# A change to a kernel

A Trainium2 kernel in raw Bass. Each change is traced through the code before it is run; then its result is given, and at the end why.

## The inputs

From the reference program:

~~~python
D_MODEL = 1024
BATCH = 1
SEQ = 512
DEPTH = 2
N_MIXERS = 2
N_LAYERS_A = (DEPTH + 1) // 2
N_LAYERS_B = DEPTH // 2
MLA_HEADS = 8
QK_NOPE = 128
QK_ROPE = 64
V_DIM = 128
Q_LORA = 384
KV_LORA = 256
ROPE_THETA = 10000.0
SWA_HEADS = 16
SWA_KV_HEADS = 4
SWA_HEAD_DIM = 64
WINDOW = 128
D_FF = 4 * D_MODEL
BLOCK_Q = 128
EPS = 1e-6
DEPTH_2 = 1
HEAD_DIM = 64
HEADS_PER_GROUP = 4
DILATED_GROUPS = ((128, 1), (512, 4), (2048, 16))
N_GROUPS = len(DILATED_GROUPS)
N_ATTN_HEADS = N_GROUPS * HEADS_PER_GROUP
ATTN_WIDTH = N_ATTN_HEADS * HEAD_DIM
ATTN_OUT_WIDTH = HEADS_PER_GROUP * HEAD_DIM
ROT_DIM = HEAD_DIM // 4
ROPE_THETA_2 = 500000.0
BLOCK = 128
POOL_WINDOWS = (2, 4, 8, 16)
POOL_GROUP_WIDTH = 128
POOL_WIDTH = len(POOL_WINDOWS) * POOL_GROUP_WIDTH
N_BRANCHES = 2
IN_WIDTH = 3 * ATTN_WIDTH + POOL_WIDTH + N_BRANCHES * D_MODEL
D_FF_2 = 2816
RMS_EPS = 1e-6
_drawn_inputs = setup_inputs
def setup_inputs(seed=0):
    out = dict(first_inputs(seed))
    for name, value in second_inputs(seed + 1).items():
        if name != "x":
            out[name + "_2"] = value
    return out
def setup_inputs(seed=0):
    import zlib
    import numpy as np
    out = dict(_drawn_inputs(seed))
    spreads = {}
    factors = {'g_mix': 5.706,
     'mla_g_q': 8.0,
     'mla_g_kv': 8.0,
     'swa_b_qkv': 8.0,
     'swa_sinks': 15.22,
     'swa_b_o': 8.0,
     'ffn1_norm_2': 6.457,
     'mix_norm_2': 6.213,
     'pool_scale_2': 18.306,
     'ffn2_norm_2': 25.495,
     'final_norm_2': 7.423}
    for name, (base, spread) in spreads.items():
        noise = np.random.default_rng([zlib.crc32(name.encode()), seed]).standard_normal(out[name].shape)
        drawn = base * np.exp(spread * noise) if base else spread * noise
        out[name] = __import__('jax').numpy.asarray(drawn.astype(out[name].dtype))
    for name, factor in factors.items():
        out[name] = (out[name] * factor).astype(out[name].dtype)
    return out
~~~

## The kernel

This version passes the check below. Parts that the changes do not touch are left out, as marked.

~~~python
import concourse.bass as bass
from concourse import mybir
from contextlib import ExitStack
S = 512
D = 1024
F32 = mybir.dt.float32
F32R = mybir.dt.float32r
I32 = mybir.dt.int32
ALU = mybir.AluOpType
ACT = mybir.ActivationFunctionType
AX = mybir.AxisListType
EPS = 1e-6
# ... lines 13 to 16 left out
FULL = slice(0, 512)
HALF = (slice(0, 256), slice(256, 512))
def flat(w):
    if w is None:
# ... lines 21 to 24 left out
class Queues:
# ... lines 26 to 28 left out
    def _add(self, eng, sem, by, fn, waits):
        tok = None
        if sem is not None:
# ... lines 32 to 35 left out
    def act(self, fn, *waits):
        return self._add("act", "act", 1, fn, waits)
    def dve(self, fn, *waits):
        return self._add("dve", "dve", 1, fn, waits)
    def pe(self, fn, *waits, sig=False):
        return self._add("pe", "pe" if sig else None, 1, fn, waits)
# ... lines 42 to 47 left out
    def play(self, eng, engine, sems):
        seen = {}
        for waits, fn, sem, by in self.q[eng]:
# ... lines 51 to 55 left out
            if sem is not None:
                ins.then_inc(sems[sem], by)
class Ring:
    def __init__(self, n):
        self.ids, self.at, self.rel, self.busy = list(range(n)), 0, [None] * n, set()
# ... lines 61 to 64 left out
    def take(self):
        for _ in self.ids:
            i = self.next()
            self.at += 1
            if i not in self.busy:
                return i
        assert False, "no slot is free"
def bass_two_blocks(nc, A, out):
# ... lines 73 to 75 left out
    with ctx:
        base = -(-nc.sbuf_base // 64) * 64
        at = [base]
        def place(nbytes):
            o = at[0]
            at[0] += nbytes
            return o
        names = [0]
        def sb(shape, dt, offset):
            names[0] += 1
            return nc.alloc_sbuf_tensor_at(f"t{names[0]}", shape, dt, offset=offset)
        o_raw = place(NRAW * 8 * KB)
        o_hi = place(NW * 8 * KB)
        o_lo = place(NW * 8 * KB)
        o_x = place(16 * KB)
        o_h = place(32 * KB)
        AR = place(66 * KB + 512)
        o_tmp = place(NTMP * 2 * KB)
        o_r = place(2 * KB)
        o_ssq = place(2 * KB)
        o_acc = place(4 * KB)
        o_c = place(4 * 512)
# ... lines 98 to 104 stand in the diff
        WLO = [sb([128, 2048], F32R, o_lo + i * 8 * KB) for i in range(NW)]
        X = sb([128, 8, S], F32, o_x)
        HHI = sb([128, 8, S], F32R, o_h)
        HLO = sb([128, 8, S], F32R, o_h + 16 * KB)
        TMP = [sb([128, S], F32, o_tmp + i * 2 * KB) for i in range(NTMP)]
        TMPR = [sb([128, S], F32R, o_tmp + i * 2 * KB) for i in range(NTMP)]
        RT = sb([128, S], F32, o_r)
        SSQ = sb([128, S], F32, o_ssq)
        ACC = sb([128, D], F32, o_acc)
        ACCR = sb([128, D], F32R, o_acc)
        CONST = sb([128, 3, 128], F32, o_c)
        ident, causal, rot = CONST[:, 0, :], CONST[:, 1, :], CONST[:, 2, :]
        ONESR = sb([128, 128], F32R, o_c + 3 * 512)
        ones = ONESR[:, :].bitcast(F32)
        VEC = sb([128, 116], F32, o_v)
# ... lines 120 to 125 stand in the diff
        XIN = sb([128, 4, D], F32, AR)
        V1 = sb([115, 128], F32, AR + 16 * KB)
        V2 = sb([96, 128], F32, AR + 17 * KB)
        V0 = sb([8, 128], F32, AR + 18 * KB)
        SC = sb([128, 8], F32, AR + 19 * KB)
        CC = sb([128, 8], F32, AR + 19 * KB + 64)
        POS = sb([128, S], I32, AR + 20 * KB)
        PA = sb([128, S], F32, AR + 22 * KB)
# ... lines 134 to 139 left out
        t_const = dma("const", CONST[:, 0:3, :], A["k_const"])
# ... lines 141 to 143 left out
        for name, ap, k in (
# ... lines 145 to 153 left out
            ("final_norm", A["final_norm_2"].rearrange("(j p) -> j p", p=128), 8),
# ... lines 155 to 172 left out
        def col(name, j=0, k=1):
            return VEC[:, rows[name] + j:rows[name] + j + k]
        invf = VEC[:, 115:116]
        SILUC = sb([128, 8], F32, o_st + 64 * 4)
        SUMS = sb([128, 8], F32, o_st + 72 * 4)
        b = banks.take()
        t = pe(lambda e, b=b: e.transpose(PS[:, b, 0:8], V0[:, :], ident[0:8, 0:8]), t_c, t_const, sig=True)
        t_e = act(lambda e, b=b: e.activation(SC[:, :], PS[:, b, 0:8], ACT.Exp, scale=-1.0), t)
        t = dve(lambda e: e.tensor_scalar(CC[:, :], SC[:, :], 1.0, None, ALU.add), t_e)
        t = dve(lambda e: e.reciprocal(SC[:, :], CC[:, :]), t)
        t_silu = dve(lambda e, b=b: e.tensor_tensor(SILUC[:, :], PS[:, b, 0:8], SC[:, :], ALU.mult), t)
        banks.rel[b] = [t_e, t_silu]
        t = dve(lambda e: e.memset(TMP[0][:, 0:128], 1.0))
        t_ones = dve(lambda e: e.tensor_copy(ONESR[:, :], TMP[0][:, 0:128]), t)
        tmps.rel[0] = t_ones
# ... lines 188 to 196 left out
        def weight(name, ap, kt, ncol, parts=None):
            plan.append(dict(kind="w", name=name, ap=ap, kt=kt, nc=ncol, parts=parts))
        def ada(l, v, kind="a"):
            w = A["w_ada"][l].rearrange("(k p) n -> p k n", p=128)
            for u in range(4):
                plan.append(dict(kind=kind, l=l, v=v, u=u, kt=2, nc=D,
                                 ap=w[:, 2 * u:2 * u + 2, v * D:(v + 1) * D]))
        def load():
# ... lines 205 to 210 left out
            ap, dst = it["ap"], it["rawv"]
# ... lines 212 to 216 left out
        def take_tmp():
            for _ in range(NTMP):
                i = tmps.take()
                if tmps.rel[i] != "held":
                    break
            rel, tmps.rel[i] = tmps.rel[i], "held"
            assert rel != "held"
            return i, TMP[i], rel
        def begin_mod(l, v, t_acc):
            held = []
            for hf in range(2):
                cs = slice(512 * hf, 512 * hf + 512)
                i, _, rel = take_tmp()
                th = act(lambda e, i=i, cs=cs: e.activation(TMPR[i][:, :], ACC[:, cs], ACT.Copy), t_acc, rel)
                tl = dve(lambda e, i=i, cs=cs: e.tensor_tensor(ACCR[:, cs], ACC[:, cs], TMPR[i][:, :].bitcast(F32),
# ... lines 232 to 234 left out
        def end_mod(l, v, held):
            dst = MOD[:, l, v * 8:v * 8 + 8]
            freed = []
            for hf, (i, cs, th, tl) in enumerate(held):
# ... lines 239 to 241 left out
                t = pe(lambda e, b=b, cs=cs: e.matmul(PS[:, b, :], ONESR[:, :], ACCR[:, cs], start=False, stop=True),
                       tl, sig=True)
# ... lines 244 to 261 left out
        def turn_row(l, v, t_row):
# ... lines 263 to 274 left out
            dst = MOD[:, l, v * 8:v * 8 + 8]
# ... lines 276 to 281 left out
        def split(later=False):
# ... lines 283 to 316 left out
            else:
                i = w_ring.take()
                it["slot"] = i
                width = it.get("wide", it["nc"])
# ... lines 321 to 478 left out
        for _ in range(NRAW):
# ... lines 480 to 488 left out
        def hs(cs):
            return [i for i in range(2) if cs == FULL or cs == HALF[i]]
        def mm3(o, wh, wl, xh, xl, first, last, waits, sig):
            pe(lambda e: e.matmul(o, wh, xh, start=first, stop=False), waits)
            pe(lambda e: e.matmul(o, wh, xl, start=False, stop=False))
            return pe(lambda e: e.matmul(o, wl, xh, start=False, stop=last), sig=sig)
        def linear(name, nunits, outs, xs, evac, swap=False, halves=False, mid=None, frees_h=False, first=None):
            its = []
            parts = HALF if halves else (FULL,)
            for hf, cs in enumerate(parts):
                tiles = [n for n in range(len(outs)) if not (swap and halves) or n // 2 == hf]
                bk = {}
                for n in tiles:
                    bk[n] = banks.take()
                    banks.busy.add(bk[n])
                k0 = 0
                for u in range(nunits):
                    if hf == 0:
                        its.append(use(name, 1 if first and u == 0 else 9))
                        if first and u == 0:
                            first()
# ... lines 510 to 512 left out
                    for n in tiles:
                        c, w = outs[n]
                        o = PS[:, bk[n], 0:w] if swap else PS[:, bk[n], cs]
                        for k in range(it["kt"]):
                            xh, xl, tx = xs(k0 + k, n, cs)
                            wh, wl = it["hi"][:, k, c:c + w], it["lo"][:, k, c:c + w]
                            end = k == it["kt"] - 1
                            waits = [it["ready"], tx, banks.rel[bk[n]] if u == 0 and k == 0 else None]
                            sig = end and (last_unit or n == tiles[-1])
                            first, last = u == 0 and k == 0, last_unit and end
                            if swap:
                                t = mm3(o, xh, xl, wh, wl, first, last, waits, sig)
                            else:
                                t = mm3(o, wh, wl, xh, xl, first, last, waits, sig)
# ... lines 527 to 534 stand in the diff
                        if last_unit and n == tiles[-1] and frees_h:
                            for i in hs(cs):
                                h_rel[i] = t
                    k0 += it["kt"]
                    if hf == len(parts) - 1:
                        done(it, t)
        x_tok = [[None, None] for _ in range(8)]
        h_tok = [[None, None] for _ in range(8)]
        h_rel = [None, None]
        ssq_rel, ssq_t = [None, None], [None, None]
        ssq2_rel, ssq2_t = [None, None], [None, None]
        r_rel = [None, None]
        SSQ2 = sb([128, S], F32, AR + 64 * KB)
        def x_at(j, cs):
            return [x_tok[j][i] for i in hs(cs)]
# ... lines 550 to 556 stand in the diff
                          [rel_t[i] for i in hs(cs)])
                for i in hs(cs):
                    acc_t[i] = new
                return
            i, tm, rel = take_tmp()
            ts = act(lambda e: e.activation(tm[:, cs], src, ACT.Square, scale=scale), t, rel)
            def add():
                new = on(lambda e: e.tensor_tensor(acc[:, cs], acc[:, cs], tm[:, cs], ALU.add), ts,
                          [acc_t[f] for f in hs(cs)])
# ... lines 566 to 591 stand in the diff
                    i, tm, free = take_tmp()
                    t = dve(lambda e, j=j, tm=tm: e.scalar_tensor_tensor(tm[:, cs], X[:, j, cs], gain(j), R[:, cs],
                                                                         ALU.mult, ALU.mult), free, t_r, x_at(j, cs),
                            t_mod)
                    if shift is None:
                        th = act(lambda e, j=j, tm=tm: e.activation(HHI[:, j, cs], tm[:, cs], ACT.Copy), t, after)
                    else:
                        th = act(lambda e, j=j, tm=tm: e.activation(HHI[:, j, cs], tm[:, cs], ACT.Identity,
                                                                    bias=shift(j)), t, after, t_mod)
                    held[j] = (i, tm, t, th)
                    for i in hs(cs):
                        rel[i] = t
                if j > chunks.start:
                    p = j - 1
                    i, tm, t, th = held.pop(p)
                    if shift is None:
                        tl = (pool if p % 2 else dve)(lambda e, p=p, tm=tm: e.tensor_tensor(HLO[:, p, cs], tm[:, cs],
                                                                       HHI[:, p, cs].bitcast(F32), ALU.subtract),
                                 t, th, after)
                    else:
                        tl = dve(lambda e, p=p, tm=tm: e.scalar_tensor_tensor(HLO[:, p, cs], tm[:, cs], shift(p),
                                                                              HHI[:, p, cs].bitcast(F32), ALU.add,
                                                                              ALU.subtract), t, th, after)
                    tmps.rel[i] = [th, tl]
                    for i in hs(cs):
                        h_tok[p][i] = [th, tl]
        def modulation(l, v):
            while not ((l, v) in mod_tok and (l, v + 1) in mod_tok):
                if late:
                    late.pop(0)[1]()
                else:
# ... lines 623 to 644 stand in the diff
            ts = slice(n * 128, n * 128 + 128)
            return HHI[:, k, ts], HLO[:, k, ts], h_tok[k][n // 2]
        def two_parts(hi, lo, src, t, *after):
            th = act(lambda e: e.activation(hi, src, ACT.Copy), t, after)
            tl = dve(lambda e: e.tensor_tensor(lo, src, hi.bitcast(F32), ALU.subtract), t, th, after)
            return [th, tl]
        def add_x(j, o, scale, t, t_scale, cs, stats=True):
            t = dve(lambda e: e.scalar_tensor_tensor(X[:, j, cs], o, scale, X[:, j, cs], ALU.mult, ALU.add),
                    t, x_at(j, cs), t_scale)
            for i in hs(cs):
                x_tok[j][i] = t
            add_up()
# ... lines 657 to 661 left out
        def closing(norm):
            return dict(halves=True, mid={(1, 0, 1): lambda: norm(0)})
        def opening(norm, at=2):
            return dict(halves=True, first=lambda: norm(2), mid={(0, 0, at): lambda: norm(1)})
        def rotated(o, t, cosv, sinv, rotm, t_tab, then, cs=FULL):
            i, tm, rel = take_tmp()
            ta = act(lambda e: e.activation(tm[:, cs], o, ACT.Copy), t, rel)
            def turn():
                b2 = banks.take()
                banks.busy.add(b2)
                tp = pe(lambda e: e.matmul(PS[:, b2, cs], rotm, tm[:, cs], start=True, stop=True), ta, banks.rel[b2],
                        t_tab, sig=True)
                t1 = pool(lambda e: e.tensor_tensor(tm[:, cs], tm[:, cs], cosv, ALU.mult), ta, tp, t_tab)
                t2 = dve(lambda e: e.tensor_tensor(PS[:, b2, cs], PS[:, b2, cs], sinv, ALU.mult), tp, t_tab)
                def finish():
                    t3 = dve(lambda e: e.tensor_tensor(tm[:, cs], tm[:, cs], PS[:, b2, cs], ALU.add), t1, t2)
                    banks.busy.discard(b2)
                    banks.rel[b2] = t3
                    tmps.rel[i] = then(tm[:, cs], t3, cs)
# ... lines 681 to 683 left out
        def stacked(dst, src, e_half, t, *after):
            a, b = slice(64 * e_half, 64 * e_half + 64), slice(64 - 64 * e_half, 128 - 64 * e_half)
            th = act(lambda e: e.activation(dst[a, :], src[a, :], ACT.Copy), t, after)
            tl = dve(lambda e: e.tensor_tensor(dst[b, :], src[a, :], dst[a, :].bitcast(F32), ALU.subtract), t, th,
                     after)
            return [th, tl]
        def doubled(hi, lo, src, e_half, t, *after, both=True):
            a = slice(64 * e_half, 64 * e_half + 64)
            b = slice(64 - 64 * e_half, 128 - 64 * e_half)
            th = act(lambda e: e.activation(hi[a, :], src[a, :], ACT.Copy), t, after)
            out = [th, act(lambda e: e.activation(hi[b, :], src[a, :], ACT.Copy), t, after)]
            for rows in (a, b)[:1 + both]:
                out.append(dve(lambda e, rows=rows: e.tensor_tensor(lo[rows, :], src[a, :], hi[a, :].bitcast(F32),
                                                                    ALU.subtract), t, th, after))
            return out
        def masked_max(P, src, mask, st, t, *waits, first=-3.0e38):
            return dve(lambda e: e.tensor_tensor_reduce(out=P, in0=src, in1=mask, scale=1.0, scalar=first, op0=ALU.add,
                                                        op1=ALU.max, accum_out=st), t, waits)
        for j in range(8):
            b = banks.take()
            for t4 in range(4):
                t = pe(lambda e, j=j, b=b, t4=t4: e.transpose(PS[:, b, t4 * 128:(t4 + 1) * 128],
                                                              XIN[:, t4, j * 128:(j + 1) * 128], ident),
                       t_x, t_const, banks.rel[b] if t4 == 0 else None, sig=(t4 == 3))
            t = act(lambda e, j=j, b=b: e.activation(X[:, j, :], PS[:, b, :], ACT.Copy), t)
            banks.rel[b] = t
            x_tok[j] = [t, t]
            add_up()
            sumsq(j, X[:, j, :], t, on=pool)
            if j % 2:
                split()
        b = banks.take()
        pe(lambda e, b=b: e.transpose(PS[:, b, 0:115], V1[:, :], ident[0:115, 0:115]), t_vec, t_const, banks.rel[b])
        t = pe(lambda e, b=b: e.transpose(PS[:, b, 128:224], V2[:, :], ident[0:96, 0:96]), sig=True)
        t_cols.append(dve(lambda e, b=b: e.tensor_copy(VEC[:, 0:115], PS[:, b, 0:115]), t))
        t_cols.append(dve(lambda e, b=b: e.tensor_copy(MOD[:, :, :].rearrange("p l v -> p (l v)"), PS[:, b, 128:224]), t))
        banks.rel[b] = t_cols[1]
# ... lines 721 to 727 stand in the diff
        C3 = TWO_PI - C1 - C2
        MAGIC = 12582912.0
        t_tab, t_arena = [], []
        def rope_angles():
            t = pool(lambda e: e.tensor_copy(PA[:, :], POS[:, :]), t_vec)
            t_ang = pool(lambda e: e.tensor_scalar(PB[:, :], PA[:, :], invf, None, ALU.mult), t)
            for dst, quarter in ((SIN, 0.0), (COS, 0.25)):
                t = pool(lambda e, quarter=quarter: e.tensor_scalar(PA[:, :], PB[:, :], 1.0 / TWO_PI, quarter, ALU.mult,
                                                                    ALU.add), t_ang)
                t = pool(lambda e: e.tensor_scalar(PC[:, :], PA[:, :], MAGIC, None, ALU.add), t)
                t = pool(lambda e: e.tensor_scalar(PA[:, :], PC[:, :], MAGIC, None, ALU.subtract), t)
                t_n, cur = t, PB
                for c, out in ((C1, PD), (C2, dst), (C3, PD)):
                    t = pool(lambda e, c=c: e.tensor_scalar(PC[:, :], PA[:, :], -c, None, ALU.mult), t)
                    t = pool(lambda e, out=out, cur=cur: e.tensor_tensor(out[:, :], PC[:, :], cur[:, :], ALU.add), t)
                    cur = out
                t = pool(lambda e, quarter=quarter: e.tensor_scalar(PC[:, :], PD[:, :], quarter * TWO_PI, 3.1415925,
                                                                    ALU.add, ALU.min), t)
                t = pool(lambda e, dst=dst: e.tensor_scalar(dst[:, :], PC[:, :], -3.1415925, None, ALU.max), t)
                t_tab.append(t)
        def rope_end():
            angles = list(t_tab)
            t_tab[:] = [act(lambda e, T=T: e.activation(T[:, :], T[:, :], ACT.Sin), angles) for T in (SIN, COS)]
            t_arena.extend(now("pe", "dve", "act", "pool"))
        rope_angles()
        split()
        split()
# ... lines 755 to 761 stand in the diff
        QRS = sb([128, 4, S], F32R, AR + 32 * KB)
        CQH = sb([128, 3, S], F32R, AR + 40 * KB)
        CQL = sb([128, 3, S], F32R, AR + 46 * KB)
        CKH = sb([128, 2, S], F32R, AR + 52 * KB)
        CKL = sb([128, 2, S], F32R, AR + 56 * KB)
        PBUF = [sb([128, 1280], F32, AR + c * KB) for c in (52, 57, 40, 45)]
        PSLOT = [0, 1, 0, 1, 2, 3, 0, 1]
        PT5 = [sb([128, 256], F32, AR + (50 + i) * KB) for i in range(2)]
# ... lines 770 to 772 left out
        def low_rank(n, gain, hi, lo, width, toks):
            held = []
            def evac(m, o, t, cs):
                if cs != HALF[1]:
                    held.append([*take_tmp(), []])
                i, tm, rel, ts = held[m]
                t = act(lambda e: e.activation(tm[:, cs], o, ACT.Copy), t, rel)
                ts.append(t)
# ... lines 781 to 797 stand in the diff
        ck_evac, ck_scale, ck_norm = low_rank(2, lambda j: col("g_kv", j), CKH, CKL, 256, ck_tok)
        linear("dq", 2, list(three), hx, cq_evac, halves=True, mid={(1, 0, 0): rope_end, (1, 0, 2): lambda: cq_scale(0)})
        def kr_then(tm, t, cs):
            kr_tok.extend(two_parts(KRH[:, cs], KRL[:, cs], tm, t, ssq_rel, r_rel))
            return list(kr_tok)
        kr_later = []
        def dkv_evac(n, o, t, cs):
            if n < 2:
                return ck_evac(n, o, t, cs)
            add_up()
            ta = rotated(o, t, COS[:, cs], SIN[:, cs], rot, t_tab, kr_then, cs)
            kr_later.append(later.pop())
# ... lines 810 to 838 left out
        for hb in range(2):
            it = use("ukv")
            for hh in range(4):
                h = 4 * hb + hh
                b = banks.take()
# ... lines 844 to 851 left out
            for t4 in range(4):
                b = banks.take()
                ts = slice(t4 * 128, t4 * 128 + 128)
                o = PS[:, b, :].rearrange("p (h c) -> p h c", c=128)
                for k in range(2):
                    t = mm3(o, CKH[:, k, ts], CKL[:, k, ts], vh[:, k, :, 128:256], vl[:, k, :, 128:256],
                            k == 0, k == 1, [banks.rel[b] if k == 0 else None], k == 1)
                tv = act(lambda e, hb=hb, t4=t4, o=o: e.activation(VV[:, 4 * hb:4 * hb + 4, t4, :], o, ACT.Copy), t,
                         t_arena)
                banks.rel[b] = tv
                vv_tok[(hb, t4)] = tv
            done(it, t)
        MSCALE = 192.0 ** -0.5
        SPOS = {3: (0, 0, 512), 2: (1, 0, 384), 0: (2, 0, 256), 1: (2, 256, 256)}
# ... lines 866 to 872 left out
        def m_scores(h):
# ... lines 874 to 890 left out
            for i in (3, 2, 0, 1):
                bk, c, _ = SPOS[i]
# ... lines 893 to 925 left out
        def m_turn(h):
            P = PBUF[PSLOT[h]]
            tl = {}
            for j in (0, 1, 3, 2):
                bk, c = TPOS[j]
                assert bk not in banks.busy, banks.busy
                for i in range(j, 4):
                    t = pe(lambda e, bk=bk, c=c, i=i, j=j: e.transpose(
                        PS[:, bk, c + (i - j) * 128:c + (i - j) * 128 + 128],
                        P[:, POFF[i] + j * 128:POFF[i] + j * 128 + 128], ident), banks.rel[bk], soft[h][i],
                        sig=(i == 3))
# ... lines 937 to 1039 left out
        def ff(l, norm, closing_norm, extra=None):
            hid_rel[:] = [now("pe", "dve", "act")] * 2
            def up(q):
                for n2 in range(2):
                    def evac(n, o, t, cs, n2=n2):
                        i, tm, rel = take_tmp()
                        ta = act(lambda e: e.activation(tm[:, cs], o, ACT.Relu), t, rel)
                        td = dve(lambda e: e.tensor_tensor(tm[:, cs], tm[:, cs], tm[:, cs], ALU.mult), ta)
# ... lines 1048 to 1077 left out
        QS = sb([128, 16, S], F32R, AR)
# ... lines 1079 to 1092 left out
        def q_evac(half):
            def evac(n, o, t, cs):
                out = []
                for e_half in range(2):
                    h = 8 * half + 2 * n + e_half
                    a, b = slice(64 * e_half, 64 * e_half + 64), slice(64 - 64 * e_half, 128 - 64 * e_half)
                    src, bias, d = o[a, :], col("bq", h)[a, :], QS[:, h, cs]
                    th = act(lambda e, d=d, a=a, src=src, bias=bias: e.activation(d[a, :], src, ACT.Identity, bias=bias),
                             t, t_arena, t_cols)
                    tl = dve(lambda e, d=d, a=a, b=b, src=src, bias=bias: e.scalar_tensor_tensor(
# ... lines 1103 to 1135 left out
        def s_scores(h):
# ... lines 1137 to 1143 left out
            for n in range(4):
# ... lines 1145 to 1149 left out
                t = pe(lambda e, o=o, qs=qs, ks=ks: e.matmul(o, QS[:, h, qs], KL[:, g, ks], start=False, stop=True),
                       sig=True)
# ... lines 1152 to 1162 left out
        def s_exps(h):
            st = ST[:, 16 * (h % 4):16 * (h % 4) + 16]
            t, te = max_tok[h], []
            for n in range(4):
                te.append(act(lambda e, n=n: e.activation(s_block(h, n), s_block(h, n), ACT.Exp,
                                                          bias=st[:, 4 + n:5 + n], scale=0.125, accum_out=st[:, 8 + n:9 + n]), t))
# ... lines 1169 to 1176 left out
        SPAIRS = [(0, 0, 0)] + [(n, w, n - 1 + w) for n in range(1, 4) for w in range(2)]
        def s_turn(h):
            pt2_of[h] = []
            for bk, lo, hi in ((2, 0, 4), (3, 4, 7)):
                for m in range(lo, hi):
                    n, w, _ = SPAIRS[m]
# ... lines 1183 to 1185 left out
                i, tm, rel = take_tmp()
                c = 128 * (hi - lo)
                if lo == 0 or h % 4:
                    t2 = act(lambda e, bk=bk, c=c, tm=tm: e.activation(tm[:, 0:c], PS[:, bk, 0:c], ACT.Copy), t, rel)
                else:
                    t2 = dve(lambda e, bk=bk, c=c, tm=tm: e.tensor_copy(tm[:, 0:c], PS[:, bk, 0:c]), t, rel)
                banks.rel[bk] = t2
                pt2_of[h].append((i, tm, t2))
            sb_rel[h % 4] = t
        def s_values(h):
            g = h // 4
            ob, off = 6 + (h // 2) % 2, 64 * (h % 2)
            for m, (n, w, kb) in enumerate(SPAIRS):
                i, tm, t = pt2_of[h][m // 4]
                tv = pe(lambda e, n=n, m=m, kb=kb, tm=tm, w=w: e.matmul(
                    PS[off:off + 64, ob, 128 * n:128 * n + 128], SV[:, kb, 64 * g:64 * g + 64],
                    tm[:, 128 * (m % 4):128 * (m % 4) + 128], start=(m == 0 or w == 0), stop=(m == 0 or w == 1)),
                    t, banks.rel[ob], sv_tok[kb], sig=(m == 6))
            for i, tm, t in pt2_of[h]:
                tmps.rel[i] = tv
            if h % 2:
                banks.rel[ob] = tv
        def s_out(j):
            ob = 6 + j % 2
            t = banks.rel[ob]
            th = act(lambda e: e.activation(HHI[:, j, :], PS[:, ob, :], ACT.Copy), t, t_h)
# ... lines 1212 to 1215 left out
        for t4 in range(4):
            b = banks.take()
            ts = slice(128 * t4, 128 * t4 + 128)
            for k in range(8):
                it = (ia, ib)[k // 4]
                t = mm3(PS[:, b, 0:256], HHI[:, k, ts], HLO[:, k, ts], it["hi"][:, k % 4, 256:512],
                        it["lo"][:, k % 4, 256:512], k == 0, k == 7, [banks.rel[b] if k == 0 else None], k == 7)
            sv_tok[t4] = dve(lambda e, t4=t4, b=b: e.tensor_tensor(SV[:, t4, :], PS[:, b, 0:256], BV[:, :], ALU.add), t,
# ... lines 1224 to 1237 left out
        for h in range(16):
# ... lines 1239 to 1248 left out
            if h == 13:
                ssq_rel[:] = r_rel[:] = now("dve") * 2
# ... lines 1251 to 1255 left out
        def so_evac(n2):
            return lambda n, o, t, cs: add_x(4 * n2 + n, o, MOD[:, 1, 16 + 4 * n2 + n:17 + 4 * n2 + n], t,
                                             mod_tok[(1, 2)], cs)
        linear("so", 2, list(four), ox, so_evac(0))
        norm = mod_norm(1, 1)
        linear("so", 2, list(four), ox, so_evac(1), frees_h=True, **closing(norm))
        def g_final(j):
            return col("g_final", j)
        def weighted(j, cs, t):
# ... lines 1265 to 1288 stand in the diff
        def glu(norm, closing_norm, between=None):
            hid_rel[:] = [now("pe", "dve", "act")] * 2
            def evac(i_hid, j, b1, b3, t1, t3, cs):
                i, tm, rel = take_tmp()
                ta = act(lambda e: e.activation(tm[:, cs], PS[:, b1, cs], ACT.Silu), t1, rel)
                td = dve(lambda e: e.tensor_tensor(tm[:, cs], tm[:, cs], PS[:, b3, cs], ALU.mult), ta, t3)
                banks.rel[b1], banks.rel[b3] = ta, td
                banks.busy.difference_update((b1, b3))
                tmps.rel[i] = hidden(i_hid, j, tm, td, cs)
            def up(blk):
                for c in range((4, 4, 3)[blk]):
                    parts = HALF if blk == 0 and c == 0 else (FULL,)
                    its = []
                    for hf, cs in enumerate(parts):
                        bk = [banks.take() for _ in range(4)]
                        banks.busy.update(bk)
                        tk = []
                        for w, name in enumerate(("w1", "w3")):
# ... lines 1307 to 1311 left out
                            for n in range(2):
                                b = bk[2 * w + n]
                                for k in range(8):
                                    ws = slice(128 * n, 128 * n + 128)
# ... lines 1316 to 1341 left out
        glu(final_norm, norm, first_norm_of_x)
# ... lines 1343 to 1346 left out
        DV = sb([128, 4, 768], F32, AR + 36 * KB)
# ... lines 1348 to 1375 left out
        def v_evac(c, w):
            def evac(n, o, t, cs):
                tv = act(lambda e: e.activation(DV[:, n, c:c + w], o, ACT.Copy), t, t_arena)
# ... lines 1379 to 1384 left out
        TALL = PS[:, 3:6, :].rearrange("p n k -> p (n k)")
# ... lines 1386 to 1433 left out
        def d_turn(s):
# ... lines 1435 to 1439 left out
            for q in range(-(-n // 4)):
# ... lines 1441 to 1446 left out
                src = TALL[:, 128 * c0:128 * c1]
                if q == 1:
                    t2 = dve(lambda e, tm=tm, w=w, src=src: e.tensor_copy(tm[:, 0:w], src), t, rel)
                else:
                    t2 = act(lambda e, tm=tm, w=w, src=src: e.activation(tm[:, 0:w], src, ACT.Copy), t, rel)
# ... lines 1452 to 1454 left out
        def d_values(s):
# ... lines 1456 to 1460 left out
            for c, (g, kb) in enumerate(bl):
                vc = 64 * (4 * g + j)
                _, tm, t = pt3_of[s][c // 4]
                tv = pe(lambda e, c=c, kb=kb, vc=vc, tm=tm: e.matmul(
# ... lines 1465 to 1482 left out
        PZ = sb([128, 2, 16 + S], F32, AR + 4 * KB)
        DH = sb([128, 4, S], F32R, AR + 9 * KB)
        DL = sb([128, 4, S], F32R, AR + 17 * KB)
        CNT = sb([128, 4, S], F32, AR + 25 * KB)
# ... lines 1487 to 1489 left out
        PZC = [sb([128, S], F32, c) for c in (o_acc, o_acc + 2 * KB, AR + 17 * KB, AR + 19 * KB)]
# ... lines 1491 to 1498 left out
        def pz_pool(n):
            cur = act(lambda e: e.activation(PZ[:, 0, 16:16 + S], PZC[n][:, :], ACT.Copy), pz_tok[n], pz_rel, t_pz)
            for step in range(n + 1):
                w = 1 << step
                src, dst = step % 2, 1 - step % 2
                cur = dve(lambda e, w=w, src=src, dst=dst: e.tensor_tensor(
# ... lines 1505 to 1508 left out
            t1 = pool(lambda e: e.tensor_tensor(tm2[:, :], PZ[:, fin, 16:16 + S], CNT[:, n, :], ALU.mult), cur, t_pz,
                      rel2)
            pz_rel[0] = t1
            t2 = pool(lambda e: e.tensor_tensor(tm2[:, :], tm2[:, :], PZC[n][:, :], ALU.subtract), t1, pz_tok[n])
# ... lines 1513 to 1549 left out
        GA = [sb([128, S], F32, AR + (25 + 2 * n) * KB) for n in range(4)]
# ... lines 1551 to 1553 left out
        def pool_out():
            it = use("pw")
            for g in range(4):
                b = banks.take()
                t = mm3(PS[:, b, :], it["hi"][:, g, :], it["lo"][:, g, :], DH[:, g, :], DL[:, g, :], True, True,
                        [it["ready"], d_tok[g], banks.rel[b]], True)
                i, tm, rel = take_tmp()
                t1 = dve(lambda e, g=g, b=b, tm=tm: e.tensor_scalar(tm[:, :], PS[:, b, :], col("pool_scale", g), None,
                                                                    ALU.mult), t, rel)
                banks.rel[b] = t1
                y_tok[g] = two_parts(YH[:, g, :], YL[:, g, :], tm[:, :], t1, t_att)
                tmps.rel[i] = y_tok[g]
# ... lines 1566 to 1568 left out
        for n2 in range(2):
# ... lines 1570 to 1573 left out
            def ba_evac(n, o, t, cs):
                a_tok[n] = dve(lambda e: e.tensor_tensor(GA[n][:, :], GA[n][:, :], o, ALU.mult), t, g_tok[n])
                return a_tok[n]
            def gp_evac(n, o, t, cs):
                i, tm, rel = take_tmp()
# ... lines 1579 to 1581 left out
            def bp_evac(n, o, t, cs, n2=n2):
                j = 4 * n2 + n
                i, tm, ta = gp[n]
                t1 = dve(lambda e: e.tensor_tensor(tm[:, :], tm[:, :], o, ALU.mult), t, ta)
                t2 = dve(lambda e: e.tensor_tensor(tm[:, :], tm[:, :], GA[n][:, :], ALU.add), t1, a_tok[n])
                ga_rel[n] = t2
                m_tok[j] = two_parts(MH[j][:, :], ML[j][:, :], tm[:, :], t2, t_pool)
                tmps.rel[i] = m_tok[j]
                return t1
# ... lines 1591 to 1597 left out
        ssq_rel[:] = r_rel[:] = h_rel[:] = now("pe") * 2
        def m_x(k, n, cs):
            return MH[k][:, cs], ML[k][:, cs], m_tok[k]
        norm = plain_norm("ffn2_norm")
        for n2 in range(2):
            linear("out", 2, list(four), m_x, lambda n, o, t, cs: add_x(4 * n2 + n, o, 1.0, t, None, cs),
                   **(closing(norm) if n2 else {}))
        OUT = sb([128, 4, D], F32, AR + 32 * KB)
        def last_norm(hf):
# ... lines 1607 to 1617 stand in the diff
                last_norm(1)
            for t4 in (2 * hf, 2 * hf + 1):
                t_o = []
                for jb in range(2):
                    b = banks.take()
                    for jj in range(4):
                        t = pe(lambda e, b=b, t4=t4, jj=jj, j=4 * jb + jj: e.transpose(
                            PS[:, b, jj * 128:jj * 128 + 128], X[:, j, t4 * 128:t4 * 128 + 128], ident),
                            x_tok[4 * jb + jj][hf], banks.rel[b], sig=(jj == 3))
                    dst = OUT[:, t4, 512 * jb:512 * jb + 512]
                    if jb:
                        t = dve(lambda e, b=b, dst=dst: e.tensor_copy(dst, PS[:, b, :]), t, hid_rel[1])
                    else:
                        t = act(lambda e, b=b, dst=dst: e.activation(dst, PS[:, b, :], ACT.Copy), t, hid_rel[1])
# ... lines 1632 to 1638 left out
        def _(e):
# ... lines 1640 to 1642 left out
        def _(e):
            Q.play("act", e, sems)
        @block.vector
        def _(e):
            Q.play("dve", e, sems)
        @block.tensor
        def _(e):
            Q.play("pe", e, sems)
        @block.gpsimd
        def _(e):
# ... lines 1653 to 1658 left out
def shape_constants():
# ... lines 1660 to 1664 left out
    ident = np.eye(128, dtype=f)
# ... lines 1666 to 1676 left out
    BIG = f(1.0e37)
# ... lines 1678 to 1680 left out
    first = np.concatenate([own, np.full((128, 128), BIG, f)], 1)
    dist = np.concatenate([first, pair], 1)
# ... lines 1683 to 1690 left out
    dcos, dsin = np.ones((128, 512), f), np.zeros((128, 512), f)
# ... lines 1692 to 1715 left out
~~~

## The check

Each version is built for the chip and then run in the instruction-level simulator with its race detector on. The run must end, and the outputs must be finite and agree with the reference within bounds. A version can fail by a data race, a semaphore race, a deadlock, NaN or inf, wrong values, a read of memory that it has not written, or a refusal by the build. The simulator fills memory that was never written with NaN and refuses most reads of bytes that still belong to an earlier tile.

## Change 1, to the kernel above

~~~diff
--- before.py
+++ after.py
@@ -98,7 +98,7 @@
         o_v = place(120 * 4)
         o_mod = place(2 * 48 * 4)
         o_gs = place(4 * 8 * 4)
-        o_st = place(80 * 4)
+        o_st = place(96 * 4)
         assert at[0] <= nc.sbuf_usable_end, at[0]
         RAW = [sb([128, 2048], F32, o_raw + i * 8 * KB) for i in range(NRAW)]
         WHI = [sb([128, 2048], F32R, o_hi + i * 8 * KB) for i in range(NW)]
@@ -120,6 +120,7 @@
         MOD = sb([128, 2, 48], F32, o_mod)
         GS = sb([128, 4, 8], F32, o_gs)
         ST = sb([128, 64], F32, o_st)
+        RS = sb([128, 16], F32, o_st + 80 * 4)
         PS = ctx.enter_context(nc.psum_tensor("PS", [128, 8, 512], F32))
         tmps = Ring(NTMP)
         banks = Ring(8)
@@ -527,8 +528,6 @@
                         flush()
                         if last_unit:
                             banks.rel[bk[n]] = evac(n, o, t, cs)
-                            if n == tiles[-1]:
-                                add_up()
                             banks.busy.discard(bk[n])
                         if mid and (hf, u, n) in mid:
                             mid[(hf, u, n)]()
@@ -550,7 +549,7 @@
         adds = []
         def add_up():
             while adds:
-                adds.pop(0)()
+                adds.pop(0)[-1]()
         def sumsq(j, src, t, cs=FULL, acc=SSQ, acc_t=ssq_t, rel_t=ssq_rel, scale=1.0, on=dve):
             if j == 0:
                 new = act(lambda e: e.activation(acc[:, cs], src, ACT.Square, scale=scale), t,
@@ -566,26 +565,60 @@
                 tmps.rel[i] = new
                 for f in hs(cs):
                     acc_t[f] = new
-            adds.append(add)
-        def rsqrt(src, t, n, dst, cs, after):
+            adds.append((acc, cs, tm, i, ts, add))
+        EPSC = RS[:, 8:9]
+        t_eps = dve(lambda e: e.memset(EPSC, EPS))
+        rs_rel = [None, None]
+        def sums(cs, acc, acc_t, rel_t, b, c):
+            mine, hf = None, HALF.index(cs)
+            for entry in [entry for entry in adds if entry[0] is acc]:
+                adds.remove(entry)
+                if entry[1] == cs:
+                    mine = entry
+                else:
+                    entry[-1]()
+            for m in range(2):
+                ts = slice(cs.start + 128 * m, cs.start + 128 * m + 128)
+                o = PS[:, b, c + m:c + m + 1]
+                t = pe(lambda e, o=o, ts=ts: e.matmul(o, acc[:, ts], ones[:, 0:1], start=True, stop=mine is None),
+                       acc_t[hf], t_ones, banks.rel[b], sig=(m == 1))
+                if mine:
+                    t = pe(lambda e, o=o, ts=ts: e.matmul(o, mine[2][:, ts], ones[:, 0:1], start=False, stop=True),
+                           mine[4], sig=(m == 1))
+            if mine:
+                tmps.rel[mine[3]] = t
+            acc_t[hf] = rel_t[hf] = t
+            return t
+        def spread(col0, t, o, *after):
             i, tm, rel = take_tmp()
-            t = dve(lambda e: e.tensor_scalar(tm[:, cs], src, 1.0 / n, EPS, ALU.mult, ALU.add), t, rel)
-            t_read = t
-            t = act(lambda e: e.activation(tm[:, cs], tm[:, cs], ACT.Sqrt), t)
-            t = dve(lambda e: e.reciprocal(dst[:, cs], tm[:, cs]), t, after)
-            tmps.rel[i] = t
-            return t_read, t
-        def rstd(n, cs=FULL):
-            add_up()
+            for m in range(2):
+                td = dve(lambda e, m=m: e.tensor_scalar(tm[:, 128 * m:128 * m + 128], ident,
+                                                        RS[:, col0 + m:col0 + m + 1], None, ALU.mult), t, t_const, rel)
+            t = tmps.rel[i] = pe(lambda e: e.matmul(o, ones, tm[:, 0:256], start=True, stop=True), td, t_ones, after,
+                                 sig=True)
+            return t, td
+        def hold():
             b = banks.take()
-            t = pe(lambda e: e.matmul(PS[:, b, cs], ones, SSQ[:, cs], start=True, stop=True),
-                   [ssq_t[i] for i in hs(cs)], t_ones, banks.rel[b], sig=True)
-            for i in hs(cs):
-                ssq_rel[i] = t
-            banks.rel[b], t = rsqrt(PS[:, b, cs], t, n, RT, cs, [r_rel[i] for i in hs(cs)])
-            return t
-        def normed(cs, gain, shift, t_r, t_mod, R=RT, rel=r_rel, chunks=range(8)):
+            banks.busy.add(b)
+            return dict(R=PS[:, b, :], b=b, rel=[None, None], t=[])
+        def let_go(r):
+            banks.rel[r["b"]] = r["rel"]
+            banks.busy.discard(r["b"])
+        def rstd(n, cs, r=None):
+            hf = HALF.index(cs)
+            r = r or hold()
+            b = banks.take()
+            t = sums(cs, SSQ, ssq_t, ssq_rel, b, 0)
+            v = RS[:, 4 * hf:4 * hf + 2]
+            t = banks.rel[b] = act(lambda e: e.activation(v, PS[:, b, 0:2], ACT.Sqrt, bias=EPSC, scale=1.0 / n), t, t_eps,
+                                   rs_rel[hf])
+            t = dve(lambda e: e.reciprocal(v, v), t)
+            t, rs_rel[hf] = spread(4 * hf, t, r["R"][:, cs], banks.rel[r["b"]])
+            r["t"].append(t)
+            return r
+        def normed(cs, gain, shift, r, t_mod, chunks=range(8)):
             held = {}
+            R, t_r, rel = r["R"], r["t"], r["rel"]
             after = [h_rel[i] for i in hs(cs)]
             for j in range(chunks.start, chunks.stop + 1):
                 if j < chunks.stop:
@@ -623,22 +656,24 @@
                     split()
             return [mod_tok[(l, v)], mod_tok[(l, v + 1)]]
         def in_steps(scale, write):
-            t_r = []
+            rs = []
             def go(step):
                 if step < 2:
-                    t_r.append(scale(step))
-                write(HALF[step % 2], t_r[-1], (range(4), range(8), range(4, 8))[step])
+                    rs.append(scale(step))
+                write(HALF[step % 2], rs[-1], (range(4), range(8), range(4, 8))[step])
+                if step:
+                    let_go(rs[-1])
             return go
         def plain_norm(name):
             return in_steps(lambda hf: rstd(D, HALF[hf]),
-                            lambda cs, t_r, chunks: normed(cs, lambda j: col(name, j), None, t_r, None, chunks=chunks))
+                            lambda cs, r, chunks: normed(cs, lambda j: col(name, j), None, r, None, chunks))
         def mod_norm(l, part):
             v = 3 * part
             t_mod = modulation(l, v)
             return in_steps(lambda hf: rstd(D, HALF[hf]),
-                            lambda cs, t_r, chunks: normed(cs, lambda j: GS[:, 2 * l + part, j:j + 1],
-                                                           lambda j: MOD[:, l, 8 * v + j:8 * v + j + 1], t_r, t_mod,
-                                                           chunks=chunks))
+                            lambda cs, r, chunks: normed(cs, lambda j: GS[:, 2 * l + part, j:j + 1],
+                                                         lambda j: MOD[:, l, 8 * v + j:8 * v + j + 1], r, t_mod,
+                                                         chunks))
         def hx(k, n, cs):
             return HHI[:, k, cs], HLO[:, k, cs], [h_tok[k][i] for i in hs(cs)]
         def hx_tok(k, n, cs):
@@ -721,7 +756,7 @@
         late.pop(0)[1]()
         split()
         split()
-        t_r = rstd(D)
+        first_r = [rstd(D, cs) for cs in HALF]
         settle(True)
         TWO_PI = 6.283185307179586
         C1, C2 = 6.28125, 0.0019350051879882812
@@ -755,7 +790,8 @@
         t_mod = modulation(0, 0)
         for hf in range(2):
             ahead()
-            normed(HALF[hf], lambda j: GS[:, 0, j:j + 1], lambda j: MOD[:, 0, j:j + 1], t_r, t_mod)
+            normed(HALF[hf], lambda j: GS[:, 0, j:j + 1], lambda j: MOD[:, 0, j:j + 1], first_r[hf], t_mod)
+            let_go(first_r[hf])
         VV = sb([128, 8, 4, 128], F32, AR)
         QNH = sb([128, 4, S], F32R, AR + 16 * KB)
         QNL = sb([128, 4, S], F32R, AR + 24 * KB)
@@ -781,17 +817,19 @@
                 add_up()
                 sumsq(m, tm[:, cs], t, cs)
                 return t
-            t_r = []
+            r = {}
             def scale_of(hf):
-                t_r.append(rstd(width, HALF[hf]))
+                r.update(rstd(width, HALF[hf], r))
             def norm():
                 for j, (i, tm, _, ts) in enumerate(held):
-                    t1 = dve(lambda e, j=j, tm=tm: e.scalar_tensor_tensor(tm[:, :], tm[:, :], gain(j), RT[:, :],
-                                                                          ALU.mult, ALU.mult), ts, t_r, ssq_t)
-                    r_rel[0] = r_rel[1] = t1
+                    t1 = dve(lambda e, j=j, tm=tm: e.scalar_tensor_tensor(tm[:, :], tm[:, :], gain(j),
+                                                                          r["R"], ALU.mult, ALU.mult), ts, r["t"],
+                             ssq_t)
+                    r["rel"][:] = [t1, t1]
                     tt = two_parts(hi[:, j, :], lo[:, j, :], tm[:, :], t1, t_arena)
                     tmps.rel[i] = tt
                     toks.append(tt)
+                let_go(r)
             return evac, scale_of, norm
         cq_tok, ck_tok, kr_tok = [], [], []
         cq_evac, cq_scale, cq_norm = low_rank(3, lambda j: col("g_q", j), CQH, CQL, 384, cq_tok)
@@ -1265,24 +1303,33 @@
             sumsq(j, X[:, j, cs], t, cs, SSQ2, ssq2_t, ssq2_rel, g_final(j), pool)
         G2 = sb([128, 8], F32, o_st + 64 * 4)
         t_g2 = dve(lambda e: e.tensor_tensor(G2[:, :], col("g_final", 0, 8), col("ffn1_norm", 0, 8), ALU.mult), t_cols)
+        t_rt = []
         def final_scale(hf):
             cs = HALF[hf]
-            t_r = rstd(D, cs)
+            r, b = hold(), banks.take()
+            sums(cs, SSQ, ssq_t, ssq_rel, b, 0)
+            t = sums(cs, SSQ2, ssq2_t, ssq2_rel, b, 2)
+            both, first = RS[:, 4 * hf:4 * hf + 2], RS[:, 4 * hf + 2:4 * hf + 4]
+            tv = dve(lambda e: e.tensor_scalar(first, PS[:, b, 0:2], 1.0 / D, EPS, ALU.mult, ALU.add), t, rs_rel[hf])
+            t = banks.rel[b] = dve(lambda e: e.scalar_tensor_tensor(both, first, EPS * D, PS[:, b, 2:4], ALU.mult,
+                                                                    ALU.add), tv)
+            t = act(lambda e: e.activation(both, both, ACT.Square, scale=1.0 / D), t)
+            t = dve(lambda e: e.reciprocal(both, both), t)
+            t, _ = spread(4 * hf, t, r["R"][:, cs], banks.rel[r["b"]])
+            r["t"].append(t)
+            t = act(lambda e: e.activation(first, first, ACT.Square), t)
+            t = dve(lambda e: e.reciprocal(first, first), t)
             b = banks.take()
-            t = pe(lambda e: e.matmul(PS[:, b, cs], ones, SSQ2[:, cs], start=True, stop=True), ssq2_t[hf],
-                   banks.rel[b], sig=True)
-            i, tm, rel = take_tmp()
-            t1 = dve(lambda e: e.tensor_tensor(tm[:, cs], PS[:, b, cs], RT[:, cs], ALU.mult), t, t_r, rel)
-            banks.rel[b] = t1
-            t2 = dve(lambda e: e.tensor_tensor(tm[:, cs], tm[:, cs], RT[:, cs], ALU.mult), t1)
-            tmps.rel[i], t3 = rsqrt(tm[:, cs], t2, D, SSQ2, cs, t)
-            return dve(lambda e: e.tensor_tensor(SSQ2[:, cs], SSQ2[:, cs], RT[:, cs], ALU.mult), t3)
-        final_norm = in_steps(final_scale, lambda cs, t_r, chunks: normed(cs, lambda j: G2[:, j:j + 1], None, t_r, t_g2,
-                                                                          SSQ2, ssq2_rel, chunks))
+            t, rs_rel[hf] = spread(4 * hf + 2, t, PS[:, b, cs], banks.rel[b])
+            banks.rel[b] = act(lambda e, b=b: e.activation(RT[:, cs], PS[:, b, cs], ACT.Copy), t, r_rel[hf])
+            t_rt.append(banks.rel[b])
+            return r
+        final_norm = in_steps(final_scale,
+                              lambda cs, r, chunks: normed(cs, lambda j: G2[:, j:j + 1], None, r, t_g2, chunks))
         def first_norm_of_x():
             for j in range(8):
                 t = dve(lambda e, j=j: e.scalar_tensor_tensor(X[:, j, :], X[:, j, :], g_final(j), RT[:, :], ALU.mult,
-                                                              ALU.mult), x_tok[j], ssq_t, ssq2_t)
+                                                              ALU.mult), x_tok[j], ssq_t, ssq2_t, t_rt)
                 x_tok[j] = [t, t]
                 r_rel[:] = [t, t]
         ff(1, norm, lambda: final_norm, weighted)
@@ -1607,11 +1654,14 @@
             if hf > 1:
                 return
             cs = HALF[hf]
-            t_r = rstd(D, cs)
+            r = rstd(D, cs)
             for j in range(8):
                 x_tok[j][hf] = dve(lambda e, j=j: e.scalar_tensor_tensor(X[:, j, cs], X[:, j, cs],
-                                                                         col("final_norm", j), RT[:, cs], ALU.mult,
-                                                                         ALU.mult), t_r, x_tok[j][hf], ssq_t[hf])
+                                                                         col("final_norm", j), r["R"][:, cs],
+                                                                         ALU.mult, ALU.mult), r["t"], x_tok[j][hf],
+                                       ssq_t[hf])
+            r["rel"][hf] = x_tok[7][hf]
+            let_go(r)
         glu(norm, last_norm)
         for hf in range(2):
             if hf:
~~~

### Trace

1. Hunks in order.
   - `o_st` grows from 80 to 96 words, and `RS` is a [128, 16] view at word 80.
   - `linear` drops its closing `add_up()`.
   - `adds` entries become tuples `(acc, cs, tm, i, ts, add)`.
   - `rsqrt` and the old `rstd` go. `EPSC`, `rs_rel`, `sums`, `spread`, `hold`, `let_go` and a new `rstd` arrive, touching PSUM banks, temporaries and `RS`.
   - `normed` takes a dict `r` whose `R` is a held PSUM bank.
   - `in_steps`, `plain_norm` and `mod_norm` pass that dict and release it.
   - The first norm makes two holds. `low_rank` shares one hold for both halves.
   - `final_scale` is rewritten, and `RT` is filled by an ACT copy tracked in `t_rt`.
   - `last_norm` reads its `R` from the held bank.

2. `RS` space. `ST` covers words 0 to 63, `SILUC` and `G2` cover 64 to 71, `SUMS` covers 72 to 79, and `RS` covers 80 to 95. Used columns are 0 to 7 plus 8 for `EPSC`. Nothing overlaps. Growth is 64 bytes, and the total cannot be formed because `NRAW`, `NW` and `NTMP` are left out.

3. Can dropping `add_up()` lose a partial sum? `sums` selects entries of its `acc`. For the initial `X` sums the entry has `cs` FULL, which differs from HALF[0], so `entry[-1]()` adds it and updates `acc_t` before the matmul's waits are built. For a half entry, `mine` is kept and its square is contracted directly by a second matmul. Two entries of the same `acc` and `cs` would overwrite `mine`, but `add_x` and the `low_rank` evac call `add_up()` before each new `sumsq`. At most one is pending per accumulator. Closed by those calls.

4. The matmuls in `sums`. The stationary operand is `acc[:, ts]`, 128 by 128, and the moving operand is `ones[:, 0:1]`, both fp32. The output is [128, 1], one token per partition. Column `c` is started and finished before column `c+1` starts. The Trainium skill's PSUM page says a start clears the bank's written bits but not its data, so column `c` survives. In `final_scale` the second call uses columns 2 and 3 in the same way.

5. `spread`. Each DVE write makes `ident` times a [128, 1] scalar, a diagonal. `matmul(o, ones, tm[:, 0:256])` then puts the scalar of token n in column n on every partition. The width is 256, as in `cs`. PE waits for `td`, the second diagonal, and `tmps.rel[i]` becomes the PE token. Shapes and waits hold.

6. The new `rstd`. ACT writes `v` as Sqrt(sum/n + EPS) after `t`, `t_eps` and `rs_rel[hf]`. DVE takes the reciprocal after ACT, and `spread` follows. This gives (mean + eps)^-1/2, matching the removed `rsqrt`. `EPSC` is written by the memset carried by `t_eps`. Correct.

7. Is a held bank written while it is read? The `closing` and `opening` order is step 0, step 2, step 1. Step 0 holds for HALF[0]; step 2 reads `rs[-1]`, still that dict, and releases it; step 1 holds anew. Each held bank gets one spread there. In `low_rank`, `{}` is falsy, so the first call holds and the second reuses. Its reader waits on `r["t"]`, which has both tokens. No conflict appears among these users. Four tile banks, one held bank and one work bank also fit in eight.

8. `final_scale`, algebra first. The removed code computed RT = v1^-1/2 with v1 = ssq/D + EPS. It then computed SSQ2 = RT * (ssq2*RT²/D + EPS)^-1/2, which equals (ssq2/D + EPS*v1)^-1/2. The new code forms `both = first * (EPS * D) + ssq2`, which divided by D is exactly the wanted argument u. Next comes `e.activation(both, both, ACT.Square, scale=1.0 / D)`.

9. Is a square what is needed? The Trainium skill's ScalarE page gives `out = func(scale * in + bias)`, so `both` becomes u². The reciprocal then gives u^-2, where u^-1/2 is wanted. The same happens to `first`: `ACT.Square` then reciprocal give v1^-2, copied to `RT`. Nothing later takes a fourth root. For u = 4 the factor is 0.0625 instead of 0.5. Agreement exists only at u = 1, and these residual means differ by token and are not normalised. This is a wrong value on every schedule.

10. Closures in the same function. Queue functions are stored and called later by `play`, from `self.q[eng]`. The lambdas for `tv` and for `both` read `PS[:, b, 0:2]` and `PS[:, b, 2:4]` with no `b=b` default. Further down the function runs `b = banks.take()` again. Both lambdas then evaluate with the second bank. `sums` wrote the first bank, since there `b` is a parameter. With several banks free the ring hands out a different index. For example, with the hold at 4 and work bank 5, the second take gives 6. So `first` and `both` are built from old contents of bank 6, not from the sums.

11. Does step 10 become a race first? `tv` waits on the last PE token of `sums`, and the TensorE page states that matmuls complete in program order, so earlier PE writes into that bank have landed. The later spread into it depends, through DVE and ACT, on these reads. The closing `ff` evacuations are `add_x` on DVE, the same queue. The exact previous user depends on lines left out. The contents are old matmul results, which are finite. Since a square rather than a square root follows, a negative value makes no NaN.

12. Consumers. `normed` uses `r["R"]` to build the GLU input, and `first_norm_of_x` multiplies `X` by `RT`. The residual and the branch are scaled wrongly per token by different amounts. The closing norm cannot undo this, because SiLU and the additions lie between.

13. Remaining order checks. `first_norm_of_x` waits on `t_rt`, so the ACT copies into `RT` precede its read. The `RT` copy waits on `r_rel[hf]`. `rs_rel[hf]` takes the second spread's `td`, which follows the first spread's on DVE. In `last_norm`, the sole `r` binding makes its lazy `r["R"]` safe, and `r["rel"][hf]` is the last reader. `kr_then` keeps `ssq_rel` and `r_rel`; where `KRH` lies is left out.

14. Weighing. Certain on every schedule are the `ACT.Square` in place of an inverse-root step (9) and the late-bound `b` reading another bank (10). Both give finite but wrong scales. A collision on the rebound bank is only possible, as is an overflow of u^-2 on tiny stale values. The forecast is a run that ends with finite outputs off the reference.

Verdict before the run: it gives wrong values (chance of passing: 3 in 100).

### Result

The version produced NaN or inf.

~~~text
NonfiniteError: dt.float32@t10_58_set:[[4096, 128], [1, 512]]_acted has 1435 nonfinite elements, 2.18963623046875%
~~~

## Trying a fix

Steps 9 and 10 hold both faults. The 1435 nonfinite elements of a 512-wide `_acted` value in `t10`, likely `X` squared, fit overflow after `u**-2` scales. `final_scale` needs `ACT.Sqrt` twice and `b=b` in both lambdas reading sums.

~~~diff
--- before.py
+++ after.py
@@ -1311,12 +1311,12 @@
             t = sums(cs, SSQ2, ssq2_t, ssq2_rel, b, 2)
             both, first = RS[:, 4 * hf:4 * hf + 2], RS[:, 4 * hf + 2:4 * hf + 4]
-            tv = dve(lambda e: e.tensor_scalar(first, PS[:, b, 0:2], 1.0 / D, EPS, ALU.mult, ALU.add), t, rs_rel[hf])
-            t = banks.rel[b] = dve(lambda e: e.scalar_tensor_tensor(both, first, EPS * D, PS[:, b, 2:4], ALU.mult,
+            tv = dve(lambda e, b=b: e.tensor_scalar(first, PS[:, b, 0:2], 1.0 / D, EPS, ALU.mult, ALU.add), t, rs_rel[hf])
+            t = banks.rel[b] = dve(lambda e, b=b: e.scalar_tensor_tensor(both, first, EPS * D, PS[:, b, 2:4], ALU.mult,
                                                                     ALU.add), tv)
-            t = act(lambda e: e.activation(both, both, ACT.Square, scale=1.0 / D), t)
+            t = act(lambda e: e.activation(both, both, ACT.Sqrt, scale=1.0 / D), t)
             t = dve(lambda e: e.reciprocal(both, both), t)
             t, _ = spread(4 * hf, t, r["R"][:, cs], banks.rel[r["b"]])
             r["t"].append(t)
-            t = act(lambda e: e.activation(first, first, ACT.Square), t)
+            t = act(lambda e: e.activation(first, first, ACT.Sqrt), t)
             t = dve(lambda e: e.reciprocal(first, first), t)
             b = banks.take()
~~~

Both reads now take the bank that `sums` wrote, and each square root followed by a reciprocal gives the removed code's inverse root. The arguments are sums of squares plus positive terms, so they stay positive. No wait, slot or byte is added. The remaining risk is a fault hidden until now, in the longer-held temporaries or held banks, or an earlier source of the overflow; the arithmetic match weighs more. Chance of passing: 86 in 100.

The patched version passed the check.

The run confirms that the four edited lines together pass; it separates neither the two `ACT.Sqrt` edits from the two `b=b` bindings nor shows the path of the overflow. Reading `t10` as `X` squared rests on left-out lines and stays unproven. The patched version was not run on a chip. The patch cures the fault, adds no wait and gives up nothing of the change. No other printed lambda needs the same binding.

## Why change 1 failed

The rule comes from the code's arithmetic and the ScalarE page's `func(scale * in + bias)`: an inverse square root here is `ACT.Sqrt` followed by `reciprocal`. The removed `rsqrt` did that, and the old `final_scale` took one bank of its own, so its stored lambdas could not see a rebound `b`.

The faulty powers explode on small values. Old contents near zero leave `first` near 1e-6 and u near 1e-12, so the factors approach 1e12 and 1e24. Smaller factors of this kind are enough: the square of a finite `X` above about 1.8e19 passes fp32's limit of about 3.4e38. Some such overflow is likely; no run followed it.

A chip would compute the same wrong powers and be harmed.

The trace in hindsight. Steps 8 to 10 reached both faulty places; the false step is 14, which forecast "finite outputs off the reference". Step 11 says of the stale contents "which are finite" and "a negative value makes no NaN". Nothing printed refutes either, but that check stopped at the square and did not follow the reciprocal and later products. Step 14 built on it and set aside "an overflow of u^-2 on tiny stale values" as only possible.

Step 9 tried only u = 4, not the floor that `first, EPS * D` sets. `ALU.mult` in `glu` multiplies two such branches, and `sumsq` squares `X` after `RT` has scaled it. Those lines showed a route to overflow before the run, if old contents lay near zero.

How far the old contents go towards zero is not printed, so finite wrong values stayed plausible, but NaN or inf needed more weight.

To carry over. When a change to a normalisation alters the power of the scale, evaluate it at the EPS floor and carry the factor through later products and squares before forecasting merely wrong values. In code that stores lambdas for later, check that no captured name such as `b` is rebound afterwards in the same function.
